# A change to a kernel

A Trainium2 kernel in raw Bass. Each change is traced through the code before it is run; then its result is given, and at the end why.

## The inputs

From the reference program:

~~~python
D_MODEL = 1024
BATCH = 1
SEQ = 512
DEPTH = 2
MEM_LEN = 256
D_FF = 2816
D_CONV = 512
CONV_WIDTH = 31
D_SGU = 512
SGU_GROUPS = 4
SGU_CHUNK = 128
SGU_GROUP_DIM = D_SGU // SGU_GROUPS
NSA_HEADS = 8
NSA_KV_GROUPS = 2
NSA_HEADS_PER_GROUP = NSA_HEADS // NSA_KV_GROUPS
NSA_HEAD_DIM = 64
CMP_LEN = 32
CMP_STRIDE = 16
SEL_BLOCK = 64
TOP_N = 16
WINDOW = 512
Q_BLOCK = 128
X_HEADS = 4
X_HEAD_DIM = 128
N_BRANCHES = 3
NEG_INF = -1e30
FORCE_SCORE = 1e4
EPS = 1e-6
COLS_CONV = 2 * D_CONV
COLS_SGU = 2 * D_SGU
COLS_Q = NSA_HEADS * NSA_HEAD_DIM
COLS_KV = 3 * 2 * NSA_KV_GROUPS * NSA_HEAD_DIM
COLS_NSA_GATE = NSA_HEADS * 3
COLS_MERGE = N_BRANCHES * D_MODEL
IN_COLS = COLS_CONV + COLS_SGU + COLS_Q + COLS_KV + COLS_NSA_GATE + COLS_MERGE
SPLITS = [COLS_CONV,
          COLS_CONV + COLS_SGU,
          COLS_CONV + COLS_SGU + COLS_Q,
          COLS_CONV + COLS_SGU + COLS_Q + COLS_KV,
          COLS_CONV + COLS_SGU + COLS_Q + COLS_KV + COLS_NSA_GATE]
~~~

The reference program's inputs, by name, type and shape:

~~~text
x: float32 [1, 512, 1024]
mem: float32 [1, 256, 1024]
norm_ffn1: float32 [2, 1024]
ffn1_wi: float32 [2, 1024, 5632]
ffn1_wo: float32 [2, 2816, 1024]
norm_mix: float32 [2, 1024]
w_in: float32 [2, 1024, 6424]
conv_w: float32 [2, 31, 512]
conv_b: float32 [2, 512]
conv_ln_g: float32 [2, 512]
conv_ln_b: float32 [2, 512]
conv_out: float32 [2, 512, 1024]
sgu_norm: float32 [2, 512]
sgu_ws: float32 [2, 4, 128, 128]
sgu_b: float32 [2, 4, 128]
sgu_out: float32 [2, 512, 1024]
nsa_q_norm: float32 [2, 64]
nsa_k_norm: float32 [2, 3, 64]
cmp_pe: float32 [2, 2, 32, 64]
cmp_w1: float32 [2, 2, 2048, 64]
cmp_w2: float32 [2, 2, 64, 64]
nsa_out: float32 [2, 512, 1024]
w_out: float32 [2, 1024, 1024]
norm_xattn: float32 [2, 1024]
mem_norm: float32 [2, 1024]
xq: float32 [2, 1024, 512]
xkv: float32 [2, 1024, 1024]
xq_norm: float32 [2, 128]
xk_norm: float32 [2, 128]
xo: float32 [2, 512, 1024]
norm_ffn2: float32 [2, 1024]
ffn2_wi: float32 [2, 1024, 5632]
ffn2_wo: float32 [2, 2816, 1024]
~~~

## The kernel

This version passes the check below. Parts that the changes do not touch are left out, as marked.

~~~python
from contextlib import ExitStack
import concourse.bass as bass
from concourse import mybir
F32 = mybir.dt.float32
F32R = mybir.dt.float32r
BF16 = mybir.dt.bfloat16
ALU = mybir.AluOpType
ACT = mybir.ActivationFunctionType
AX_X = mybir.AxisListType.X
P = 128
EPS = 1e-6
NEG = -1e30
def trunk(nc, x, mem, norm_ffn1, ffn1_wi, ffn1_wo, norm_mix, w_in, conv_w, conv_b, conv_ln_g,
          conv_ln_b, conv_out, sgu_norm, sgu_ws, sgu_b, sgu_out, nsa_q_norm, nsa_k_norm, cmp_pe,
          cmp_w1, cmp_w2, nsa_out, w_out, norm_xattn, mem_norm, xq, xkv, xq_norm, xk_norm, xo,
          norm_ffn2, ffn2_wi, ffn2_wo, out):
    _, T, D = x.shape
    L = norm_ffn1.shape[0]
    M = mem.shape[1]
    F = ffn1_wo.shape[1]
    CONV_W, DC = conv_w.shape[1:]
    GROUPS, CHUNK = sgu_b.shape[1:]
    DS = sgu_norm.shape[1]
    DH = nsa_q_norm.shape[1]
    XDH = xq_norm.shape[1]
    CMP_LEN = cmp_pe.shape[2]
    HEADS = nsa_out.shape[1] // DH
    KVG = 2
    CMP_STRIDE = CMP_LEN // 2
    NCMP = (T - CMP_LEN) // CMP_STRIDE + 1
    assert T == 512 and D == 1024 and DC == 512 and DS == 512 and CHUNK == P and GROUPS == 4
    assert DH == 64 and HEADS == 8 and XDH == P and M == 256 and F % P == 0 and NCMP == 31
    KD = D // P
    KB = DC // P
    TT = T // P
    FT = F // P
    C_SGU, C_Q = 2 * DC, 2 * DC + 2 * DS
    C_KV = C_Q + HEADS * DH
    C_NG = C_KV + 6 * KVG * DH
    C_MG = C_NG + 3 * HEADS
    PAIRS = HEADS // KVG
    NG = 3 * HEADS
    slope = [2.0 ** (-8.0 * (h + 1) / HEADS) for h in range(HEADS)]
    CH = [8, 8, FT - 16]
    FFN = 2 * FT + 3 * KD
    U_MIX = FFN
    U_CONV = U_MIX
    U_KV = U_CONV + 8
    U_Q0 = U_KV + 6
    U_SGU = U_Q0 + 1
    U_Q1 = U_SGU + 8
    U_NG = U_Q1 + 1
    U_QP2 = U_NG + 2
    U_G = U_QP2 + 2
    U_XK = U_G + 48
    U_WO = U_XK + 4
    U_XQ = U_WO + 8
    U_XV = U_XQ + 4
    U_XO = U_XV + 4
    U_F2 = U_XO + 4
    U = U_F2 + FFN
    assert U % 4 == 0
    ctx = ExitStack()
    with ctx:
        def sb(name, shape, dt=F32):
            return ctx.enter_context(nc.sbuf_tensor(name, shape, dt))
        raw = sb("raw", [P, 2, KD, P])
        wH = sb("wH", [P, 4, KD, P], F32R)
        wL = sb("wL", [P, 4, KD, P], F32R)
        xT = sb("xT", [P, KD, T])
        gxH = sb("gxH", [P, KD, T], F32R)
        gxL = sb("gxL", [P, KD, T], F32R)
        hH = sb("hH", [P, 8, T], F32R)
        hL = sb("hL", [P, 8, T], F32R)
        big = sb("big", [P, 8 * T])
        convb = sb("convb", [P, 4 * (T + CONV_W - 1) + 4 * T])
        qT = sb("qT", [P, 4, T])
        kT = sb("kT", [P, 2, T])
        VW = DH + 1
        vtok = sb("vtok", [P, 4, 4 * VW])
        prob = sb("prob", [P, 6 * T])
        pc = sb("pc", [P, 2, KVG, TT, 32])
# ... lines 83 to 89 stand in the diff
        xden = sb("xden", [P, 2, TT])
        rstd = sb("rstd", [P, T])
        rv = sb("rv", [P, T])
        sacc = sb("sacc", [P, T])
        sq = sb("sq", [P, 2, T])
        tb = sb("tb", [P, 2, T])
        tab = sb("tab", [P, T])
        wsT = sb("wsT", [P, 4, P])
        wsn = sb("wsn", [P, 4, P])
        bbc = sb("bbc", [P, 4, P])
        gbc = sb("gbc", [P, DS])
        rsN = sb("rsN", [P, TT])
        vss = sb("vss", [P, TT])
        ident = sb("ident", [P, P])
        ones = sb("ones", [P, P])
        bdon = sb("bdon", [P, P])
        tri = sb("tri", [P, P])
        tabc = sb("tabc", [P, 4, NCMP])
        valid = sb("valid", [P, 4])
        eps = sb("eps", [P, 1])
        w2 = sb("w2", [P, 1, DH])
        hc = sb("hc", [P, 2, 32])
        kcn = sb("kcn", [P, P])
        vcs = sb("vcs", [32, KVG, VW])
        gates = sb("gates", [P, TT, 3 * HEADS])
        nb = sb("nb", [P, 2, 2, KVG])
        dn = sb("dn", [P, 2, 2, KVG])
        wv = sb("wv", [P, 2, 2, KVG])
        nbc = sb("nbc", [P, KVG, TT])
        wc = sb("wc", [P, KVG, TT])
        g8 = sb("g8", [P, PAIRS + 1])
        islope = sb("islope", [P, PAIRS])
        mst = sb("mst", [P, 2])
        exp_table = sb("exp_table", [P, 1])
        NP_ROWS = 94
        NPAR = NP_ROWS + 4 * CONV_W
        pall = sb("pall", [P, L + 1, NP_ROWS])
        cwt = sb("cwt", [P, P])
        par = sb("par", [P, NPAR])
        TP = T + CONV_W - 1
        cin = convb[:, 0:4 * TP].rearrange("p (j t) -> p j t", j=4)
        cacc = convb[:, 4 * TP:4 * TP + 4 * T].rearrange("p (j t) -> p j t", j=4)
        HL = CMP_LEN // 2
        w1 = [t.rearrange("p (j e) -> p j e", j=HL) for t in (big[:, 0:2 * T], prob[:, 0:2 * T])]
        kvx = [t.rearrange("p (g t) -> p g t", g=KVG)
               for t in (big[:, 2 * T:4 * T], prob[:, 4 * T:6 * T])]
        blk = [big[:, (4 + 2 * i) * T:(4 + 2 * i) * T + CMP_LEN * NCMP]
               .rearrange("p (j g n) -> p j g n", j=HL, g=KVG) for i in range(2)]
        uG = big[:, 0:4 * T].rearrange("p (j t) -> p j t", j=4)
        vG = big[:, 4 * T:8 * T].rearrange("p (a c) -> p a c", a=TT)
        mrg = big[:, :].rearrange("p (j t) -> p j t", j=8)
        xnat = big[:, :].rearrange("p (a d) -> p a d", a=TT)
        sil, sr, hb = tmp3[:, 0, :], tmp3[:, 1, :], tmp3[:, 2, :]
        memn = att[:, :, :, :].rearrange("p a b t -> p (a b t)").rearrange("p (a d) -> p a d", a=2)
        memH = gxH[:, 0:4, :].rearrange("p a t -> p (a t)").rearrange("p (k m) -> p k m", k=KD)
        memL = gxL[:, 0:4, :].rearrange("p a t -> p (a t)").rearrange("p (k m) -> p k m", k=KD)
        kx = kT[:, :, :].rearrange("p a t -> p (a t)").rearrange("p (h m) -> p h m", h=4)
        vx = vtok[:, :, :].rearrange("p a b -> p (a b)")[:, 0:8 * XDH]\
            .rearrange("p (a h c) -> p a h c", a=2, h=4)
        xP = prob[:, 0:4 * T].rearrange("p (i c m) -> p i c m", i=2, c=TT)
        xpt = big[:, :].rearrange("p (h a t) -> p h a t", h=4, a=2)
        vt = vtok[:, :, :].rearrange("p a (g c) -> p a g c", g=4)
        pt = sq
        def merged_tile(h, gx, k):
            return (h if k < 4 else gx)[:, k, :]
        def xnorm_tile(h, k):
            return h[:, (k + 4) % KD, :]
        ctab = convb[:, 0:4 * P].rearrange("p (a c) -> p a c", a=4)
        G_F1, G_MIX, G_X, G_MEM, G_F2 = 0, 8, 16, 24, 32
        P_CB, P_LG, P_LB, P_SG = 40, 44, 48, 52
        P_XQ, P_XK, P_NQ, P_NK, P_PE, P_CW = 56, 57, 58, 59, 62, NP_ROWS
        def col(c, rows=slice(0, P)):
            return par[rows, c:c + 1]
        pg = ctx.enter_context(nc.psum_tensor("pg", [P, 4, T], F32))
        pA = ctx.enter_context(nc.psum_tensor("pA", [P, 4, T], F32))
# ... lines 165 to 170 stand in the diff
        RING = 2
        def pair_col(s):
            return s // TT, COLS[s % TT]
        def probs(s):
            w = T if s % 2 == 0 else T // 2
            at = 0 if s % 2 == 0 else 4 * T
            return prob[:, at:at + 4 * w].rearrange("p (b e n) -> p b e n", b=2, e=KVG)
        def entries(s):
            c = COLS[s % TT]
            return [(b, k) for b in range(2) for k in range(c + 1)] + [(2, 0)]
        def groups(s):
            n = len(entries(s))
            return [entries(s)[i:i + 2] for i in range(0, n, 2)]
        EXTRA = {3: "q2", 4: "mean", 6: "var", 10: "q3"}
        EXTRA_AT = {3: 4, 4: 4, 6: 5, 10: 3}
        order, seq = ["q1"], []
        for i in range(1, NS + 1):
            for g in range(len(groups(i - 1))):
                order.append((i - 1, g))
                seq.append((i - 1, g))
            if i in EXTRA:
                order.append(EXTRA[i])
        TURN_AT = {2: (0, 3), 3: (0, 3, 6), 4: (0, 3, 6, 11), 5: (0, 3, 6, 10, 12)}
        VALUE_AT = {2: {8: (0, 1)}, 3: {8: (0, 1), 11: (2,)}, 4: {8: (0, 1), 16: (2, 3)},
                    5: {8: (0, 1), 14: (2, 3), 17: (4,)}}
        STEP = {key: n for n, key in enumerate(order)}
        GRP = {key: n for n, key in enumerate(seq)}
        NSTEP, NGRP = len(STEP), len(GRP)
        def last_group(s):
            return s, len(groups(s)) - 1
        slots = []
        for i in range(NS):
            if i == 0:
                slots.append("c0")
            slots += [(i, 0), (i, 1)]
            if i % TT == TT - 1 and i // TT + 1 < PAIRS:
                slots.append(f"c{i // TT + 1}")
        SLOT = {key: n for n, key in enumerate(slots)}
        NSC = len(SLOT)
        def gate_unit(n):
            return U_G + (n if n < 2 else 2 * n - 1)
        def branch_unit_of(n):
            return U_G + (2 * n + 2 if n < 23 else 47)
        def rows_of(u):
            if U_NG <= u < U_QP2:
                return 4
            if U_G <= u < U_XK and u in [branch_unit_of(n) for n in range(24)]:
                return 4
            return KD
        XSTEP = {key: n for n, key in enumerate(
            [("z", 0), ("z", 1), (0, 0), (0, 1), ("z", 2), (1, 0), (1, 1), ("z", 3),
             (2, 0), (2, 1), (3, 0), (3, 1)])}
        def mm_index(n):
            return n if n < 6 else {12: 6, 13: 7, 15: 8}[n]
        rises = {}
        def sig(name, per_layer, lead=0):
            rises[name] = (per_layer, lead)
            return ctx.enter_context(nc.semaphore(name))
        def risen(s, layer, n):
            per_layer, lead = rises[s.name]
            return layer * per_layer + (lead + n)
        landed = [sig(f"landed{i}", 32 * (U // 2)) for i in range(2)]
        split_h = sig("split_h", U)
        split_l = sig("split_l", U, 2)
        unit_mm = sig("unit_mm", U, 4)
        evac = sig("evac", U, 8)
        gx_h = sig("gx_h", 4 * KD)
        gx_l = sig("gx_l", 4 * KD)
        sq_done = sig("sq_done", 4 * KD)
        sq_used = sig("sq_used", 4 * KD, 2)
        stat_in = sig("stat_in", NSTAT - 1)
# ... lines 242 to 304 left out
        xst_out = sig("xst_out", len(XSTEP))
        x_rt = sig("x_rt", 4)
        x_b = sig("x_b", 4)
# ... lines 308 to 344 left out
        def _(sp):
            def k_rows(w):
                return w.rearrange("(k p) c -> p k c", p=P)
            def unit(l, u, i, src, kt=KD):
                s = u % 2
                sp.wait_ge(split_l, risen(split_l, l, u - 1 + 4 * i))
                half = kt // 2
                for h in (1, 0):
                    sp.dma_start(raw[:, s, h * half:(h + 1) * half, :], src(h, half))\
                        .then_inc(landed[s], 16)
            def cols_of(w, c0):
                def src(h, half):
                    return k_rows(w)[:, h * half:(h + 1) * half, c0:c0 + P]
                return src
            def at_col(w, c0, width=P):
                def src(h, half):
                    return k_rows(w)[:, h * half:(h + 1) * half, bass.ds(c0, width)]
                return src
            def param_loads():
# ... lines 364 to 370 left out
                for half in range(2):
                    cols = slice(half * DH, (half + 1) * DH)
                    for g, at in ((nsa_q_norm.rearrange("l (a c) -> a l c", a=1), P_NQ),
                                  (nsa_k_norm.rearrange("l a c -> a l c"), P_NK),
                                  (cmp_pe.rearrange("l i (a b) c -> i b a l c", b=2)[0, half], P_PE),
                                  (cmp_pe.rearrange("l i (a b) c -> i b a l c", b=2)[1, half], P_PE + HL)):
                        n = g.shape[0]
                        sp.dma_start(ctab[at:at + n, 0:L, cols], g).then_inc(pro_par, 16)
            def small_loads(l):
# ... lines 380 to 388 left out
                for half in range(2):
                    r = slice(half * DH, (half + 1) * DH)
                    for i in range(2):
                        rows = cmp_w1[l][i].rearrange("(j b d) e -> b d j e", b=2, d=DH)
                        load_small(w1[i][r, :, :], rows[half])
                    load_small(w2[r, 0, :], cmp_w2[l][half])
# ... lines 395 to 424 left out
            for l in range(L):
# ... lines 426 to 433 left out
                def pair_cols(j):
                    def src(h, half):
# ... lines 436 to 443 left out
                def row_tiles(w, c0, i):
                    def src(h, half):
# ... lines 446 to 504 left out
                def two_tiles(w, m):
                    def src(h, half):
                        return k_rows(w)[:, :, (m + h) * P:(m + h + 1) * P]
                    return src
                for i in range(4):
                    wide(U_XV + i, row_tiles(xkv[l], 4 * XDH, i))
# ... lines 511 to 523 left out
        def _(pool):
# ... lines 525 to 568 left out
            for l in range(L):
                lows(l, 0, U_KV)
                k, o, term = 0, cacc[:, CT, :], wsn[:, :, :].rearrange("p g t -> p (g t)")
                for u in range(U_KV, U_XK):
# ... lines 573 to 575 left out
                    for _ in range(0 if u < U_KV + 2 else 1 if u < U_G else 2):
# ... lines 577 to 579 left out
                        if k == 0:
                            pool.tensor_scalar(o, cin[:, CT, 0:T], w, col(P_CB + CT), ALU.mult,
                                               ALU.add)
                        else:
                            pool.tensor_scalar(term, cin[:, CT, k:k + T], w, 0.0, ALU.mult,
                                               ALU.add)
                            pool.drain()
                            pool.tensor_tensor(o, o, term, ALU.add)
# ... lines 588 to 594 left out
        def _(pe):
# ... lines 596 to 640 left out
            def stat(l, s, weights, n=T):
                pe.wait_ge(stat_in, risen(stat_in, l, s + 1 if s < 6 else s))
                mm(pO[:, 0:n], weights[:, :], sacc[:, 0:n], start=True, stop=True)\
# ... lines 644 to 671 left out
            def ffn(l, u, f, n_norm, s_norm):
                ft = 0
                for ch, n in enumerate(CH):
# ... lines 675 to 691 left out
                    for m in range(KD):
                        unit(l, u + m, 0, n, lambda k: hH[:, k, :], lambda k: hL[:, k, :],
                             before=hid if m == 0 else None)
                        if l == 0 and f == 0 and ch == 0 and m == 0:
                            pe.wait_ge(pro_par, 16 * (10 + 8))
                            for j in range(L):
                                last = turn(pT[:, j * P:j * P + NP_ROWS],
# ... lines 699 to 714 left out
            turn(pT[:, 0:KD], ctab[0:KD, 0, :], KD).then_inc(gain_tr, 1)
# ... lines 716 to 719 left out
            for l in range(L):
                ffn(l, 0, 0, 0, 0)
                def v_rows(n):
                    pe.wait_ge(t_free, risen(t_free, l, n + 1))
                    pe.wait_ge(evac, risen(evac, l, U_KV + 4 + 2 * n))
                    for a in range(TT):
                        last = turn(pT[:, a * P:(a + 1) * P], tb[:, n, a * P:(a + 1) * P])
# ... lines 727 to 732 left out
                for g in range(GROUPS):
                    last = turn(pT[:, g * P:(g + 1) * P], wsn[:, g, :])
# ... lines 735 to 738 left out
                for a in range(TT):
                    last = turn(pO[:, a:a + 1], rstd[0:1, a * P:(a + 1) * P], 1)
# ... lines 741 to 779 left out
                def gates_turned():
                    pe.wait_ge(t_free, risen(t_free, l, 3))
                    pe.wait_ge(ng_sig, risen(ng_sig, l, 1))
                    for a in range(TT):
                        last = turn(pT[:, a * P:(a + 1) * P], hb[:, a * P:(a + 1) * P])
                    last.then_inc(ng_tr, 1)
                def mixed(c):
# ... lines 787 to 791 left out
                    for g in range(GROUPS):
                        last = mm(pO[:, g * P:(g + 1) * P], vG[:, c, g * P:(g + 1) * P],
# ... lines 794 to 817 left out
                def t_bank(key):
# ... lines 819 to 823 left out
                    return pT
# ... lines 825 to 840 left out
                def values(s, g):
# ... lines 842 to 852 left out
                    for x, (b, k) in enumerate(groups(s)[g]):
                        for e in range(KVG):
                            at = slice((2 * x + e) * P, (2 * x + e + 1) * P)
                            o = pO[e * DH:(e + 1) * DH, c * P:(c + 1) * P]
# ... lines 857 to 951 left out
                def x_bank(key):
# ... lines 953 to 955 left out
                    return pT
# ... lines 957 to 1078 left out
        def _(act):
# ... lines 1080 to 1099 left out
            def norm(l, n, gain, dst, u0, late=False, lead=0, held=False):
                def high(k):
# ... lines 1102 to 1107 left out
                    copy(dst(k), xT[:, k, :], scale=col(gain + k)).then_inc(gx_h, 1)
# ... lines 1109 to 1130 left out
            def root(l, s, dst, scale, n=T):
                act.wait_ge(stat_mm, risen(stat_mm, l, mm_index(s) + 1))
                act.activation(dst[:, 0:n], pO[:, 0:n], ACT.Sqrt, bias=eps[:, 0:1],
                               scale=scale).then_inc(stat_rt, 1)
# ... lines 1135 to 1166 left out
            def first_high(k):
                act.wait_ge(pro_tr, k + 1)
                copy(gxH[:, k, :], first_bank(k), scale=col(G_F1 + k)).then_inc(gx_h, 1)
# ... lines 1170 to 1193 left out
            for l in range(L):
# ... lines 1195 to 1230 left out
                for a in range(TT):
# ... lines 1232 to 1235 left out
                    act.activation(vG[:, a, :], pg[:, (U_SGU + a) % 4, :], ACT.Gelu_apprx_tanh,
                                   scale=rsN[:, a:a + 1]).then_inc(evac, 1)
                ahead(l, U_SGU + 4)
                for j in range(4, 8):
                    if j > 4:
                        ahead(l, U_SGU + j)
                    if j == 4:
# ... lines 1243 to 1248 left out
                        act.activation(vss[:, :], vss[:, :], ACT.Sqrt, bias=eps[:, 0:1],
                                       scale=1.0 / DS).then_inc(v_sum, 1)
# ... lines 1251 to 1256 left out
                def merge_gate(n):
                    t = tb[:, n % 2, :]
                    act.wait_ge(evac, risen(evac, l, gate_unit(n) + 1))
                    act.activation(t, t, ACT.Tanh, scale=0.5).then_inc(mg_sig, 1)
                def exps_c(j):
                    act.wait_ge(c_nb, risen(c_nb, l, j + 1))
                    for e in range(KVG):
                        t = pc[:, j % 2, e, :, 0:NCMP]
                        last = act.activation(t, t, ACT.Exp, scale=slope[j + 4 * e])
                    last.then_inc(c_exp, 1)
                def exps(s, b):
# ... lines 1268 to 1270 left out
                    for e in range(KVG):
                        t = probs(s)[:, b, e, 0:n]
                        act.activation(t, t, ACT.Exp, bias=nb[:, s % 2, b, e:e + 1], scale=-1.0,
                                       accum_out=dn[:, s % 2, b, e:e + 1])
                    act.drain().then_inc(p_exp, 1)
                def weighted(s):
                    n = (pair_col(s)[1] + 1) * P
                    act.wait_ge(wt_in, risen(wt_in, l, s + 1))
                    for b in range(2 if s < NS // 2 else 1):
                        for e in range(KVG):
                            t = probs(s)[:, b, e, 0:n]
                            last = copy(t, t, scale=wv[:, s % 2, b, e:e + 1])
                    last.then_inc(p_in, 1)
                def turned_out(s, g):
# ... lines 1285 to 1290 left out
                    copy(pt[0:rows, n % RING, 0:m], pT[0:rows, 0:m]).then_inc(st_out, 1)
                def pair_high(j):
# ... lines 1293 to 1296 left out
                    copy(hH[:, BR["C"] + j, :], pO).then_inc(c_h, 1)
# ... lines 1298 to 1301 left out
                act.activation(hb, sr, ACT.Tanh, scale=0.5).then_inc(ng_sig, 1)
# ... lines 1303 to 1307 left out
                act.activation(rv[:, :], rv[:, :], ACT.Sqrt).then_inc(mid_rt, 1)
                act.activation(exp_table[:, :], eps[:, 0:1], ACT.Exp)
# ... lines 1310 to 1316 left out
                for i in range(1, NS + 1):
                    n = len(groups(i - 1))
                    if i == 5:
                        act.wait_ge(pv, risen(pv, l, GRP[last_group(3)] + 1))
                        copy(qT[:, 0, :], pO).then_inc(o_st, 1)
# ... lines 1322 to 1342 left out
                    ahead(l, gate_unit(i + 1))
                    for g in range(2, min(n, 4)):
                        turned_out(i - 1, g)
                    if i < NS:
                        exps(i, 1)
                    if i == 8:
                        conv_high(2)
                    for g in range(4, n):
                        turned_out(i - 1, g)
                    if i < NS:
                        weighted(i)
                    merge_gate(i)
                    if i in (3, 6, 10):
                        act.wait_ge(st_out, risen(st_out, l, STEP[EXTRA[i]] + 1))
                        act.activation(rv[:, :], rv[:, :], ACT.Sqrt).then_inc(mid_rt, 1)
                    if i == 7:
                        for k in range(KB):
                            act.wait_ge(ln_sc, risen(ln_sc, l, k + 1))
                            act.activation(cacc[:, k, :], cacc[:, k, :], ACT.Silu,
                                           bias=col(P_LB + k), scale=col(P_LG + k))
                        act.drain()
                    if i == 8:
                        conv_high(3)
                def merged_high(m):
                    if m == 4:
                        act.wait_ge(unit_mm, risen(unit_mm, l, gate_unit(23) + 1))
                    act.wait_ge(m_in, risen(m_in, l, m + 1))
                    copy(merged_tile(hH, gxH, m), mrg[:, m, :]).then_inc(m_h, 1)
                for m in range(8):
                    if m == 0:
                        pair_high(3)
                    ahead(l, branch_unit_of(NS + m))
                    if NS + 1 + m < 24:
                        merge_gate(NS + 1 + m)
                    if 1 <= m <= 4:
                        merged_high(m - 1)
                    if NS + 2 + m < 24:
                        ahead(l, gate_unit(NS + 2 + m))
                    if m == 3:
                        act.wait_ge(memld, risen(memld, l, 16))
                        for a in range(2):
                            act.activation(sq[:, :, :].rearrange("p a t -> p (a t)"),
                                           memn[:, a, :], ACT.Square, accum_out=mst[:, a:a + 1])
                            act.drain()
                        act.activation(mst[:, :], mst[:, :], ACT.Sqrt, bias=eps[:, 0:1],
                                       scale=1.0 / D).then_inc(mem_st, 1)
                    if m == 6:
                        act.wait_ge(unit_mm, risen(unit_mm, l, gate_unit(23) + 1))
                        for i in range(4):
                            act.wait_ge(mem_tr, risen(mem_tr, l, i + 1))
                            for k in range(2):
                                kk = 2 * i + k
                                last = copy(memH[:, kk, :], pA[:, i, k * M:(k + 1) * M],
                                            scale=col(G_MEM + kk))
                            last.then_inc(mem_h, 1)
                for m in range(4, 6):
                    merged_high(m)
                for h in range(4):
                    ahead(l, U_XK + h)
                    if h == 1:
                        merged_high(6)
                        merged_high(7)
                root(l, 12, rv, 1.0 / XDH)
                ahead(l, U_WO)
                root(l, 13, rv, 1.0 / XDH)
                norm(l, 2, G_X, lambda k: xnorm_tile(hH, k), U_WO, lead=1,
                     held=True)
                def x_square(h):
                    act.wait_ge(evac, risen(evac, l, U_XQ + h + 1))
                    if h >= 2:
                        act.wait_ge(xst_mm, risen(xst_mm, l, XSTEP["z", h - 2] + 1))
# ... lines 1414 to 1420 stand in the diff
                        act.wait_ge(xst_mm, risen(xst_mm, l, XSTEP[h - 2, 1] + 1))
                    for c in range(TT):
                        act.activation(xP[:, h % 2, c, :], pS[:, c // 2, c % 2 * M:(c % 2 + 1) * M],
                                       ACT.Exp, bias=xb[:, h, c:c + 1], scale=xsc[:, h, c:c + 1],
                                       accum_out=xden[:, h % 2, c:c + 1])
                    act.drain().then_inc(x_exp, 1)
                def x_turned_out(h, a):
                    act.wait_ge(xst_mm, risen(xst_mm, l, XSTEP[h, a] + 1))
                    copy(xpt[:, h, a, :], pT).then_inc(xst_out, 1)
                def x_rows(a):
                    if a == 0:
                        act.wait_ge(xv_mm, risen(xv_mm, l, 1))
                    else:
                        act.wait_ge(unit_mm, risen(unit_mm, l, U_XV + 4))
                    copy(vx[:, a, :, :], pg[:, (U_XV + a) % 4, :]
                         .rearrange("p (h c) -> p h c", h=4)).then_inc(evac, (1, 3)[a])
                def x_high(h):
                    act.wait_ge(xpv, risen(xpv, l, h + 1))
                    copy(hH[:, h, :], xpo[h % 2]).then_inc(xo_h, 1)
                x_square(0)
                ahead(l, U_XQ + 1)
                x_root(0)
                x_exps(0)
                x_square(1)
                ahead(l, U_XQ + 2)
                x_root(1)
                x_turned_out(0, 0)
                x_exps(1)
                x_turned_out(0, 1)
                x_square(2)
                ahead(l, U_XQ + 3)
                x_root(2)
                x_turned_out(1, 0)
                x_exps(2)
                x_turned_out(1, 1)
                x_square(3)
                ahead(l, U_XV)
                x_root(3)
                x_turned_out(2, 0)
                x_exps(3)
                ahead(l, U_XV + 1)
                x_turned_out(2, 1)
                ahead(l, U_XV + 2)
                ahead(l, U_XV + 3)
                x_turned_out(3, 0)
                x_rows(0)
                x_rows(1)
                x_turned_out(3, 1)
                x_high(0)
                x_high(1)
                ahead(l, U_XO)
                x_high(2)
                x_high(3)
                ahead(l, U_XO + 1)
                ahead(l, U_XO + 2)
                norm(l, 3, G_F2, gx_tile, U_XO, True)
                ahead(l, U_F2)
                root(l, 15, rstd, 1.0 / D)
                act.wait_ge(par_in, risen(par_in, l, 2))
                ffn(l, U_F2, (4, G_F1, gx_tile) if l < L - 1 else None, 1)
            for a in range(TT):
                if FIN[a] is fin_act:
                    act.wait_ge(fin_tr, a + 1)
                    copy(xnat[:, a, T:2 * T], pg[:, a, :]).then_inc(fin_act, 1)
        @block.vector
        def _(dve):
            TTt, TS, STT = dve.tensor_tensor, dve.tensor_scalar, dve.scalar_tensor_tensor
            def ready(l, u, i=0):
                dve.wait_ge(unit_mm, risen(unit_mm, l, u + 1 + 4 * i))
                return pg[:, u % 4, :]
            def scaled(dst, l, u, by=None):
                bank = ready(l, u)
                return TTt(dst, bank, rstd[:, :] if by is None else by, ALU.mult).then_inc(evac, 1)
            def stat_given(s):
                dve.drain().then_inc(stat_in, 1)
            def root_of(l, s, dst, n=T):
                dve.wait_ge(stat_rt, risen(stat_rt, l, mm_index(s) + 1))
                dve.reciprocal(dst[:, 0:n], dst[:, 0:n])
                dve.drain()
            def norm(l, n, dH, dL, gain, update, late=False, held=False):
                def low(k):
                    dve.wait_ge(gx_h, risen(gx_h, l, KD * n + k + 1))
                    STT(dL(k), xT[:, k, :], col(gain + k), dH(k).bitcast(F32),
                        ALU.mult, ALU.subtract).then_inc(gx_l, 1)
                def add(k):
# ... lines 1506 to 1510 left out
                    else:
                        TTt(sacc[:, :], sacc[:, :], sq[:, k % 2, :], ALU.add).then_inc(sq_used, 1)
                for k in range(KD):
# ... lines 1514 to 1516 left out
                    if k >= 2 and not late:
                        add(k - 2)
                for k in range(4 if held else KD - 1, KD):
                    low(k)
                for k in range(0 if late else KD - 2, KD):
                    add(k)
# ... lines 1523 to 1527 left out
            def residual(l, u, by):
                def update(k):
                    bank = ready(l, u + k)
                    STT(xT[:, k, :], bank, by, xT[:, k, :], ALU.mult, ALU.add).then_inc(evac, 1)
                return update
            def ffn(l, u, f, last_norm):
                ft = 0
                for ch, n in enumerate(CH):
                    with dve.Fori(0, n // 2) as i:
                        for c in range(2):
                            hid = f * FT + ft + c + 1 + 2 * i
                            bank = ready(l, u + 2 * c, i)
                            TTt(tb[:, 0, :], bank, rstd[:, :], ALU.mult).then_inc(evac, 1)
                            dve.wait_ge(silu, risen(silu, l, hid))
                            TTt(sr, ffn_sil, rstd[:, :], ALU.mult)
                            dve.drain()
                            bank = ready(l, u + 2 * c + 1, i)
                            TTt(ffn_hid, bank, sr, ALU.mult).then_inc(evac, 1)
# ... lines 1546 to 1548 left out
                            TTt(hL[:, slot, :].rearrange(flat), ffn_hid,
# ... lines 1550 to 1554 left out
                    else:
                        for m in range(KD):
                            residual(l, u, 0.5)(m)
                            if l == 0 and f == 0 and ch == 0 and m == 0:
                                dve.wait_ge(par_tr, 1)
                                dve.tensor_copy(par[:, KD:NP_ROWS], pT[:, KD:NP_ROWS])\
                                    .then_inc(par_in, 1)
                                for j in range(1, L):
                                    dve.tensor_copy(pall[:, j, :], pT[:, j * P:j * P + NP_ROWS])
# ... lines 1564 to 1576 left out
            dve.tensor_copy(par[:, G_F1:G_F1 + KD], pT[:, 0:KD])
            dve.drain().then_inc(gain_in, 1)
            dve.sem_inc(evac, risen(evac, 0, 0) - 3)
            for k in range(KD):
                dve.wait_ge(gx_h, k + 1)
                STT(gxL[:, k, :], first_bank(k), col(G_F1 + k), gxH[:, k, :].bitcast(F32),
                    ALU.mult, ALU.subtract).then_inc(gx_l, 1)
            for k in range(KD):
# ... lines 1585 to 1588 left out
                else:
                    TTt(sacc[:, :], sacc[:, :], sq[:, k % 2, :], ALU.add).then_inc(sq_used, 1)
            stat_given(None)
            def gains():
                TS(g8[:, 0:PAIRS], islope[:, :], col(P_NQ), None, ALU.mult)
                TS(g8[:, PAIRS:PAIRS + 1], col(P_XQ), col(P_XK), float(XDH) ** -0.5, ALU.mult,
                   ALU.mult)
# ... lines 1596 to 1600 left out
            for l in range(L):
# ... lines 1602 to 1607 left out
                def squares(src, n=T):
                    dve.drain()
                    TTt(sacc[:, 0:n], src, src, ALU.mult)
                    stat_given(None)
                def normed(l, s, x_, g, n=T):
                    root_of(l, s, rv, n)
                    return STT(x_, x_, g, rv[:, 0:n], ALU.mult, ALU.mult)
# ... lines 1615 to 1617 left out
                def conv(count, last_held=False):
                    while count and any(taps[j] < CONV_W for j in inputs):
                        for j in [j for j in inputs if taps[j] < CONV_W][:2]:
# ... lines 1621 to 1630 left out
                            if k == 0:
                                TS(to, cin[:, j, 0:T], w, col(P_CB + j), ALU.mult, ALU.add)
                            else:
                                STT(to, cin[:, j, k:k + T], w, o, ALU.mult, ALU.add)
# ... lines 1635 to 1640 left out
                def conv_input(j):
                    dve.wait_ge(conv_sig, risen(conv_sig, l, j + 1))
                    TTt(cin[:, j, CONV_W - 1:TP], tb[:, 0, :], sil, ALU.mult)
# ... lines 1644 to 1649 left out
                for j in range(4):
                    scaled(tb[:, 0, :], l, U_CONV + 2 * j)
                    if j == 0:
                        dve.wait_ge(ws_tr, risen(ws_tr, l, 1))
                        TTt(wsT[:, :, :], pT[:, :].rearrange("p (g t) -> p g t", g=4),
                            bass.AP(tensor=tri[:, :].tensor, offset=tri[:, :].offset,
                                    ap=[tri[:, :].ap[0], [0, 4], [1, P]]), ALU.mult)\
# ... lines 1657 to 1663 left out
                dve.tensor_copy(rsN[:, :], pO[:, 0:TT]).then_inc(rs_in, 1)
# ... lines 1665 to 1669 left out
                def v_copied(n):
                    dve.wait_ge(v_tr, risen(v_tr, l, n + 1))
                    dve.tensor_copy(vt[:, :, 2 * n:2 * n + 2, 0:DH],
                                    pT.rearrange("p (a g c) -> p a g c", a=4, g=2))\
# ... lines 1674 to 1684 left out
                for i in range(2):
                    for g in range(KVG):
# ... lines 1687 to 1692 left out
                        last = TTt(blk[i][:, :, g, :], src, pe_, ALU.add)
# ... lines 1694 to 1710 left out
                for j in range(4, 8):
# ... lines 1712 to 1716 left out
                    if j == 5:
                        dve.wait_ge(v_sum, risen(v_sum, l, 1))
                        dve.reciprocal(vss[:, :], vss[:, :])
                        dve.drain()
                        for a in range(TT):
                            STT(vG[:, a, :], vG[:, a, :], vss[:, a:a + 1], gbc[:, :], ALU.mult,
                                ALU.mult)
# ... lines 1724 to 1732 left out
                TTt(sr, sr, hb, ALU.add).then_inc(ng_in, 1)
                def mixed(c):
                    dve.wait_ge(sg_mm, risen(sg_mm, l, c + 1))
                    t = (sil, sq[:, 1, :])[c % 2]
                    TTt(t, pO, bbc[:, :, :].rearrange("p g t -> p (g t)"), ALU.add)
                    dve.drain()
                    uc = uG[:, :, c * P:(c + 1) * P]
                    TTt(uc, uc, t.rearrange("p (g t) -> p g t", g=4), ALU.mult)\
                        .then_inc(sg_out, 1)
                def maxes_c(j):
# ... lines 1743 to 1746 left out
                    for e in range(KVG):
                        src = pS[:, e, 0:P].rearrange("p (c n) -> p c n", c=TT)
                        last = TTt(t[:, e, :, :], src[:, :, 0:NCMP], tabc[:, :, :], ALU.add)
# ... lines 1750 to 1757 left out
                    TTt(t, t, m, ALU.add).then_inc(c_nb, 1)
                def weigh_c(j):
                    t = pc[:, j % 2, :, :, 0:NCMP].rearrange("p e c n -> p (e c) n")
                    dve.wait_ge(c_exp, risen(c_exp, l, j + 1))
                    dve.tensor_reduce(wc[:, :, :].rearrange("p e c -> p (e c)"), t, AX_X, ALU.add)
                    dve.drain()
                    dve.reciprocal(wc[:, :, :], wc[:, :, :])
# ... lines 1765 to 1768 left out
                    TTt(wc[:, :, :], wc[:, :, :], g, ALU.mult)
# ... lines 1770 to 1773 left out
                    TTt(t, t, w, ALU.mult).then_inc(c_in, 1)
                def maxes(s, b):
# ... lines 1776 to 1782 left out
                    for e in range(KVG):
                        last = dve.tensor_tensor_reduce(
                            probs(s)[:, b, e, 0:n], pS[:, e, 0:n], tab[:, T - n:T],
                            -slope[j + 4 * e], 3.0e38, ALU.add, ALU.min,
                            nb[:, s % 2, b, e:e + 1])
                    last.then_inc(s_out, 1)
                def weigh(s):
                    j, c = pair_col(s)
                    dve.wait_ge(p_exp, risen(p_exp, l, 2 * s + 2))
                    dve.reciprocal(wv[:, s % 2, :, :], dn[:, s % 2, :, :])
# ... lines 1793 to 1796 left out
                    TTt(wv[:, s % 2, :, :], wv[:, s % 2, :, :], g, ALU.mult).then_inc(wt_in, 1)
                    if s >= NS // 2:
                        dve.drain()
                        for e in range(KVG):
                            t = probs(s)[:, 1, e, 0:(c + 1) * P]
                            last = TS(t, t, wv[:, s % 2, 1, e:e + 1], None, ALU.mult)
# ... lines 1803 to 1805 left out
                def branch(n):
# ... lines 1807 to 1810 left out
                    STT(t, tb[:, n % 2, :], 1.0, bank, ALU.add, ALU.mult).then_inc(evac, 1)
# ... lines 1812 to 1814 left out
                    last = TTt(mrg[:, m, :], mrg[:, m, :], t, ALU.add)
                    if n >= 16:
                        last.then_inc(m_in, 1)
                def low(name, first, part=range(KB)):
                    src = uG if name == "B" else cacc
                    for k in part:
                        dve.wait_ge(br_h, risen(br_h, l, first + k + 1))
                        TTt(hL[:, BR[name] + k, :], src[:, k, :],
                            hH[:, BR[name] + k, :].bitcast(F32), ALU.subtract).then_inc(br_l, 1)
                def pair_low(j):
                    dve.wait_ge(c_h, risen(c_h, l, j + 1))
                    TTt(hL[:, BR["C"] + j, :], qT[:, 0, :] if j == 0 else pO,
                        hH[:, BR["C"] + j, :].bitcast(F32), ALU.subtract).then_inc(c_l, 1)
                def middle_out(key):
                    dve.wait_ge(st_mm, risen(st_mm, l, STEP[key] + 1))
                    if key == "mean":
                        last = TS(sil, pT, -1.0 / DC, None, ALU.mult)
                    else:
                        last = TS(rv[:, :], pT, 1.0 / (DC if key == "var" else DH), EPS, ALU.mult,
                                  ALU.add)
# ... lines 1835 to 1841 left out
                TS(gates[:, :, :], pT[:, :].rearrange("p (a c) -> p a c", a=4)[:, :, 0:NG], 0.5,
                   0.5, ALU.mult, ALU.add)
                dve.drain()
                cmp0 = gates[:, 0, 0:NG:3]
                TS(cmp0, cmp0, valid[:, 0:1], None, ALU.mult).then_inc(t_free, 1)
# ... lines 1847 to 1858 left out
                def late_pair(j):
                    dve.wait_ge(mid_rt, risen(mid_rt, l, {1: 1, 2: 2, 3: 4}[j]))
                    dve.reciprocal(rv[:, :], rv[:, :])
                    dve.drain()
                    STT(qT[:, j, :], qT[:, j, :], g8[:, j:j + 1], rv[:, :], ALU.mult, ALU.mult)
                    dve.drain().then_inc(q_ok, 1)
                def centred(k):
                    TTt(cacc[:, k, :], cacc[:, k, :], sil, ALU.add)
                def squared(k):
                    dve.drain()
                    TTt(sacc[:, :] if k == 0 else hb, cacc[:, k, :], cacc[:, k, :], ALU.mult)
                    dve.drain()
                    if k:
                        TTt(sacc[:, :], sacc[:, :], hb, ALU.add)
                for i in range(1, NS + 1):
# ... lines 1874 to 1888 left out
                    if i == 7:
                        dve.wait_ge(mid_rt, risen(mid_rt, l, 3))
                        dve.reciprocal(rv[:, :], rv[:, :])
                        dve.drain()
                        for k in range(KB):
                            TTt(cacc[:, k, :], cacc[:, k, :], rv[:, :], ALU.mult)\
# ... lines 1895 to 1926 left out
                        late_pair(1)
                    if i == 4:
                        late_pair(2)
                    if i == 3:
                        conv(KB * CONV_W)
                        dve.wait_ge(conv_in, risen(conv_in, l, 1))
                        TTt(sacc[:, :], cacc[:, 0, :], cacc[:, 1, :], ALU.add)
                        dve.drain()
                        for k in (2, 3):
                            TTt(sacc[:, :], sacc[:, :], cacc[:, k, :], ALU.add)
                            dve.drain()
                        stat_given(None)
                    if i == 5:
                        squared(0)
                        squared(1)
                    if i == 9:
                        squares(qT[:, 3, :])
                    if i == 10:
                        late_pair(3)
                def merged_low(m):
                    dve.wait_ge(m_h, risen(m_h, l, m + 1))
                    TTt(merged_tile(hL, gxL, m), mrg[:, m, :],
                        merged_tile(hH, gxH, m).bitcast(F32), ALU.subtract).then_inc(m_l, 1)
                def memory_low(i):
                    bank = pA[:, i, :]
                    dve.wait_ge(mem_h, risen(mem_h, l, i + 1))
                    for k in range(2):
                        kk = 2 * i + k
                        last = STT(memL[:, kk, :], bank[:, k * M:(k + 1) * M], col(G_MEM + kk),
                                   memH[:, kk, :].bitcast(F32), ALU.mult, ALU.subtract)
                    last.then_inc(mem_l, 1)
                pair_low(3)
                for m in range(8):
                    if NS + 1 + m < 24:
                        gate(NS + 1 + m)
                    if m == 7:
                        for i in range(4):
                            memory_low(i)
                    branch(NS + m)
                    if m == 4:
                        for k in range(4):
                            merged_low(k)
                    if m == 4:
                        dve.wait_ge(mem_st, risen(mem_st, l, 1))
                        dve.reciprocal(mst[:, :], mst[:, :])
                        dve.drain()
                        for a in range(2):
                            last = TS(memn[:, a, :], memn[:, a, :], mst[:, a:a + 1], None, ALU.mult)
                        last.then_inc(mem_sc, 1)
                for h in range(4):
                    bank = ready(l, U_XK + h)
                    dve.tensor_copy(kx[:, h, :], bank[:, 0:M]).then_inc(evac, 1)
                    if h == 1:
                        squares(kT[:, 0, :])
                    if h == 2:
                        merged_low(4)
                for m in range(5, 8):
                    merged_low(m)
                normed(l, 12, kT[:, 0, :], g8[:, PAIRS:PAIRS + 1])
                dve.drain().then_inc(xk_ok, 1)
                squares(kT[:, 1, :])
                normed(l, 13, kT[:, 1, :], g8[:, PAIRS:PAIRS + 1])
                dve.drain().then_inc(xk_ok, 1)
                norm(l, 2, lambda k: xnorm_tile(hH, k), lambda k: xnorm_tile(hL, k), G_X,
                     residual(l, U_WO, 0.5), held=True)
                def x_query(h):
                    bank = ready(l, U_XQ + h)
                    dve.tensor_copy(qT[:, h, :], bank).then_inc(evac, 1)
                def x_mean(h):
                    dve.wait_ge(xst_mm, risen(xst_mm, l, XSTEP["z", h] + 1))
# ... lines 1997 to 2014 stand in the diff
                    dve.reciprocal(d, d)
                    dve.drain()
                    for c in range(TT):
                        t = xP[:, h % 2, c, :]
                        last = TS(t, t, d[:, c:c + 1], None, ALU.mult)
                    last.then_inc(x_p, 1)
                def x_low(h):
                    dve.wait_ge(xo_h, risen(xo_h, l, h + 1))
                    TTt(hL[:, h, :], xpo[h % 2], hH[:, h, :].bitcast(F32), ALU.subtract)\
                        .then_inc(xo_l, 1)
                x_query(0)
                x_mean(0)
                x_max(0)
                x_query(1)
                x_weigh(0)
                x_mean(1)
                x_max(1)
                x_query(2)
                x_weigh(1)
                x_mean(2)
                x_max(2)
                x_query(3)
                x_weigh(2)
                x_mean(3)
                x_max(3)
                x_weigh(3)
                for h in range(4):
                    x_low(h)
                def xo_update(k):
                    if k < 4:
                        dve.wait_ge(xo_mm, risen(xo_mm, l, k + 1))
                    else:
                        dve.wait_ge(unit_mm, risen(unit_mm, l, U_XO + k - 3))
                    TTt(xT[:, k, :], pg[:, (U_XO + k) % 4, :], xT[:, k, :], ALU.add)\
                        .then_inc(xo_ev if k < 4 else evac, 1)
                norm(l, 3, gx_high, gx_low, G_F2, xo_update, True)
                root_of(l, 15, rstd)
                par_of(l + 1)
                ffn(l, U_F2, 1, (4, gx_high, gx_low, G_F1) if l < L - 1 else None)
                dve.drain()
            for a in range(TT):
                if FIN[a] is fin_dve:
                    dve.wait_ge(fin_tr, a + 1)
                    dve.tensor_copy(xnat[:, a, T:2 * T], pg[:, a, :]).then_inc(fin_dve, 1)
_INS = ['x', 'mem', 'norm_ffn1', 'ffn1_wi', 'ffn1_wo', 'norm_mix', 'w_in', 'conv_w', 'conv_b',
        'conv_ln_g', 'conv_ln_b', 'conv_out', 'sgu_norm', 'sgu_ws', 'sgu_b', 'sgu_out',
        'nsa_q_norm', 'nsa_k_norm', 'cmp_pe', 'cmp_w1', 'cmp_w2', 'nsa_out', 'w_out', 'norm_xattn',
        'mem_norm', 'xq', 'xkv', 'xq_norm', 'xk_norm', 'xo', 'norm_ffn2', 'ffn2_wi', 'ffn2_wo']
def kernel(**inputs):
    import numpy as np
    import concourse.bacc as bacc
    from concourse.bass_utils import run_bass_kernel_spmd
    nc = bacc.Bacc("TRN2", target_bir_lowering=False, num_devices=1,
                   dynamic_dma_scratch_size=1024)
    arrays, args = {}, []
    for name in _INS:
        a = np.ascontiguousarray(inputs[name])
        arrays[f"in_{name}"] = a
        args.append(nc.dram_tensor(f"in_{name}", a.shape, mybir.dt.from_np(a.dtype),
                                   kind="ExternalInput").ap())
    shape = arrays["in_x"].shape
    args.append(nc.dram_tensor("out_y", shape, F32, kind="ExternalOutput").ap())
    trunk(nc, *args)
    r = run_bass_kernel_spmd(nc, [arrays], core_ids=[0])
    return r.results[0]["out_y"]
~~~

## The check

Each version is built for the chip and then run in the instruction-level simulator with its race detector on. The run must end, and the outputs must be finite and agree with the reference within bounds. A version can fail by a data race, a semaphore race, a deadlock, NaN or inf, wrong values, a read of memory that it has not written, or a refusal by the build. The simulator fills memory that was never written with NaN and refuses most reads of bytes that still belong to an earlier tile.

## Change 1, to the kernel above

~~~diff
--- before.py
+++ after.py
@@ -83,7 +83,6 @@
         att = prob[:, 0:4 * T].rearrange("p (a b t) -> p a b t", a=2, b=2)
         kvc = att[:, 1, :, :]
         tmp3 = sb("tmp3", [P, 3, T])
-        xnm = sb("xnm", [P, 4, TT])
         xvar = sb("xvar", [P, TT])
         xsc = sb("xsc", [P, 4, TT])
         xb = sb("xb", [P, 4, TT])
@@ -165,6 +164,8 @@
         pS, pT, pO = pA[:, 0:2, :], pA[:, 2, :], pA[:, 3, :]
         ffn_sil, ffn_hid = pA[:, 0, :], pA[:, 1, :]
         xpo = (pO, pA[:, 0, :])
+        x_var, x_sqr, x_neg = [pO[:, 16 * i:16 * i + 16].rearrange("p (h c) -> p h c", h=4)
+                               for i in range(3)]
         NSTAT = 16
         COLS = (3, 0, 2, 1)
         NS = PAIRS * TT
@@ -1414,7 +1415,10 @@
                     act.activation(sq[:, h % 2, :], qT[:, h, :], ACT.Square).then_inc(x_sq, 1)
                 def x_root(h):
                     act.wait_ge(xst_out, risen(xst_out, l, XSTEP["z", h] + 1))
-                    act.activation(xsc[:, h, :], xsc[:, h, :], ACT.Sqrt).then_inc(x_rt, 1)
+                    act.activation(xsc[:, h, :], x_var[:, h, :], ACT.Ln)
+                    act.drain()
+                    act.activation(xsc[:, h, :], xsc[:, h, :], ACT.Exp, scale=-0.5)\
+                        .then_inc(x_rt, 1)
                 def x_exps(h):
                     act.wait_ge(x_b, risen(x_b, l, h + 1))
                     if h >= 2:
@@ -1997,18 +2001,22 @@
                     if h == 0:
                         TS(xvar[:, :], pT[:, 0:4], EPS / D, EPS * EPS, ALU.mult, ALU.add)
                         dve.drain()
-                    STT(xsc[:, h, :], pT[:, 4:8], 1.0 / XDH, xvar[:, :], ALU.mult, ALU.add)\
+                    STT(x_var[:, h, :], pT[:, 4:8], 1.0 / XDH, xvar[:, :], ALU.mult, ALU.add)\
                         .then_inc(xst_out, 1)
                 def x_max(h):
                     dve.wait_ge(xs_mm, risen(xs_mm, l, h + 1))
                     for half in range(2):
-                        dve.tensor_reduce(xnm[:, h, 2 * half:2 * half + 2],
+                        dve.tensor_reduce(x_neg[:, h, 2 * half:2 * half + 2],
                                           pS[:, half, :].rearrange("p (c m) -> p c m", c=2),
                                           AX_X, ALU.max, negate=True)
                     dve.wait_ge(x_rt, risen(x_rt, l, h + 1))
-                    dve.reciprocal(xsc[:, h, :], xsc[:, h, :])
+                    TTt(x_sqr[:, h, :], x_var[:, h, :], xsc[:, h, :], ALU.mult)
                     dve.drain()
-                    TTt(xb[:, h, :], xnm[:, h, :], xsc[:, h, :], ALU.mult).then_inc(x_b, 1)
+                    STT(x_sqr[:, h, :], x_sqr[:, h, :], -0.5, xsc[:, h, :], ALU.mult, ALU.mult)
+                    dve.drain()
+                    STT(xsc[:, h, :], x_sqr[:, h, :], 1.5, xsc[:, h, :], ALU.add, ALU.mult)
+                    dve.drain()
+                    TTt(xb[:, h, :], x_neg[:, h, :], xsc[:, h, :], ALU.mult).then_inc(x_b, 1)
                 def x_weigh(h):
                     d = xden[:, h % 2, :]
                     dve.wait_ge(x_exp, risen(x_exp, l, h + 1))
~~~

### Trace

1. The diff, hunk by hunk.
 - Hunk 1 removes the SBUF tensor `xnm` [P, 4, 4].
 - Hunk 2 adds three views of `pO`, which is `pA[:, 3, :]`: `x_var` in columns 0 to 15, `x_sqr` in 16 to 31 and `x_neg` in 32 to 47. All three lie in one 2 KiB PSUM bank.
 - Hunk 3 changes ScalarE's `x_root`. Sqrt on SBUF `xsc` becomes Ln from `x_var` into `xsc`, a drain, then Exp with scale -0.5 and the `x_rt` increment.
 - Hunk 4 changes VectorE's `x_mean`, which now writes `x_var`. `x_max` now writes `x_neg`, and after `x_rt` it replaces the reciprocal with three steps through `x_sqr`, then forms `xb`. No semaphore count changes.

2. Removed name. `xnm` was written and read in `x_max`, and both places now use `x_neg`. The four heads select columns 4h to 4h+3 inside each view: head 0 of `x_neg` is columns 32 to 35 and head 3 is 44 to 47. Halves 0 and 1 write two columns each, so all four are written before the final TTt. SBUF shrinks by 64 bytes per partition. No unwritten read here.

3. Operand legality. A VectorE instruction may take at most one tensor input from PSUM; the Trainium skill's PSUM page states that a second is read as zeros.
 - `x_mean`: `pT[:, 4:8]` is PSUM, `xvar` is SBUF.
 - First refinement op: `x_var` PSUM, `xsc` SBUF.
 - Second and third: `x_sqr` PSUM, `xsc` SBUF.
 - Last: `x_neg` PSUM, `xsc` SBUF.
 Each has one PSUM tensor input, outputs are fp32, and all operands start at partition 0. These are legal.

4. Arithmetic. With v the variance and y = exp(-0.5 ln v), the ops give v·y, then -0.5·v·y², then (1.5 - 0.5·v·y²)·y. That is one Newton step for 1/sqrt(v). For v = 4 and y = 0.5 the values are 2, -0.5, 0.5, which is the fixed point. v is positive because `xvar` includes EPS·EPS plus a scaled sum of squares. `xb` remains minus the maximum times the scale. A drain stands between each dependent pair, and the Ln-to-Exp pair has one too. Values are sound if accesses are ordered.

5. Could TensorE overwrite `pO` while the views are live? `stat` writes `pO`, and statistic 13 is read by `root(l, 13, ...)`. VectorE's `normed` waits for that root through `stat_rt` long before `x_mean(0)`. Statistic 15 follows the norm after the output projection. The attention value product goes to `xpo[0]`, which is `pO`, for heads 0 and 2. It needs `vx`, filled by `x_rows(0)`. On ScalarE, `x_rows(0)` comes after `x_exps(3)`, which waits `x_b` for head 3, incremented by the final TTt that reads `x_neg`. The TensorE lines are left out, but the product's data dependence puts it after the last view read. TensorE is not the problem.

6. Can ScalarE and VectorE be in this bank at once? For head 0, `x_mean(0)` ends with `STT(x_var[:, h, :], ...)` and `.then_inc(xst_out, 1)`. That releases ScalarE, whose next line is `act.activation(xsc[:, h, :], x_var[:, h, :], ACT.Ln)`, a read of bank 3 of `pA`. VectorE goes straight on to `x_max(0)`: `dve.wait_ge(xs_mm, risen(xs_mm, l, h + 1))`, then two `tensor_reduce` writing `x_neg[:, 0, 0:2]` and `x_neg[:, 0, 2:4]`. Those are writes to the same bank on the same 128 partitions. The wait that would follow ScalarE, `dve.wait_ge(x_rt, ...)`, stands after both reductions. Columns differ (0 to 3 against 32 to 35), so bytes do not overlap, but the bank does.

7. Does `xs_mm` supply the missing order? It is the score product's completion, and its incrementing lines are left out. The scores need queries, keys and free `pS` banks. For head 0 nothing printed makes them depend on `x_root(0)`. For head 1 the banks are freed by `x_exp` of head 0, and ScalarE's list is `x_root(0)`, `x_exps(0)`, `x_square(1)`, `ahead`, `x_root(1)`. So the freeing event precedes `x_root(1)` and gives no order after it. For head 3 the same holds: `x_exps(2)` is before `x_root(3)`. The only printed `x_rt` wait is the one placed after the reductions. Every head leaves the Ln read and the reductions unordered.

8. Was this pair harmless before? Previously the Sqrt read and wrote SBUF `xsc`, while the reductions read `pS` and wrote SBUF `xnm`; no shared PSUM bank arose between them. The exposure comes from moving both buffers. The PSUM page says any pairing of ScalarE read and VectorE write on one bank and quadrant raises a collision, disjoint columns included. The windows are close: the Ln becomes ready on the same `xst_out` increment after which VectorE starts two reductions of 512 elements each.

9. Remaining `pO` pairs. After `x_rt`, VectorE's refinement touches `pO` only when the Ln has finished, since ScalarE drains and then runs Exp. ScalarE's next Ln waits for `x_mean(h + 1)`, later in VectorE's order, and `x_exps` reads `pS` and SBUF only. Those pairs close. `x_high` reads `xpo` after `xpv`, also later.

10. Weighing. Values, operand rules, lifetimes against TensorE and semaphore counts hold. One fault stands: for each head, ScalarE's Ln read of `x_var` and VectorE's reduction writes to `x_neg` share a PSUM bank with nothing between them. The forecast is a PSUM bank conflict, first at head 0 of layer 0's cross attention. The remaining doubt is whether an omitted TensorE wait orders the scores after the root, or whether the detector counts disjoint columns.

Verdict before the run: it fails with a data race (chance of passing: 17 in 100).

### Result

The version failed with a data race.

~~~text
PsumBankConflict: PSUM bank conflict (core 0): Activation READ(pA) and the earlier DVE WRITE(pA) both use PSUM bank 7, partitions 0-31, and nothing orders them: the earlier instruction is DVE instruction #728 and engine Activation is only synchronized with DVE instructions through #726.
Prior Instruction I-18596 : DVE TensorReduce out=[dt.float32@pA_set+1570:[[2048, 128], [1, 2]]] in=[dt.float32@pA_set+512:[[2048, 128], [256, 2], [1, 256]]] op=AluOpType.max axis=AxisListType.X negate=True 
Current Instruction I-15245 : ACT Activation wait:S[xst_out]>=1 out=[dt.float32@xsc_set:[[16, 128], [1, 4]]] in=[dt.float32@pA_set+1536:[[2048, 128], [1, 4]], 0, 1, 0] func=ActivationFunctionType.Ln 
~~~

## Trying a fix

Steps 6 and 7 found it. Offset 1536 is the Ln's `x_var`; 1570 is head 0's second `x_neg` reduction, DVE #728, while `xst_out` covers only #726. A repair must put the reductions behind the Ln; the existing `x_rt` wait does so for every head when moved up.

~~~diff
--- before.py
+++ after.py
@@ -2006,9 +2006,9 @@
                 def x_max(h):
                     dve.wait_ge(xs_mm, risen(xs_mm, l, h + 1))
+                    dve.wait_ge(x_rt, risen(x_rt, l, h + 1))
                     for half in range(2):
                         dve.tensor_reduce(x_neg[:, h, 2 * half:2 * half + 2],
                                           pS[:, half, :].rearrange("p (c m) -> p c m", c=2),
                                           AX_X, ALU.max, negate=True)
-                    dve.wait_ge(x_rt, risen(x_rt, l, h + 1))
                     TTt(x_sqr[:, h, :], x_var[:, h, :], xsc[:, h, :], ALU.mult)
                     dve.drain()
~~~

`x_rt` rises after the Ln has drained, so both reductions follow that read; the next Ln waits for `x_mean(h + 1)`, later in VectorE's order. No count changes. The reductions signal nothing that `x_root` needs, so the earlier wait adds no cycle. Remaining risk lies in the left-out TensorE waits around `pO` and in the accuracy of Ln, Exp and the Newton step; passing is likely. Chance of passing: 87 in 100.

The patched version passed the check.

The run confirms that `x_rt`, moved ahead of the reductions, cures the fault; the patched version was not run on a chip. "must put the reductions behind the Ln" is too strong: keeping `x_neg` in SBUF or another free bank would also part the two accesses. The patch keeps the change's views but gives up the reductions' overlap with `x_root`, its Exp included. The forecast names TensorE's `pO` waits as left out.

## Why change 1 failed

The deciding rule is on the Trainium skill's PSUM page: two engines may not use one bank and quadrant at once, even at disjoint columns. Before the change, Sqrt worked on SBUF `xsc` and the maxima went to SBUF `xnm`, so this pair shared no bank. A chip would be exposed too: the page measures a collision error, and colliding reads mostly get wrong data. That was not run for this kernel.

The trace in hindsight. The forecast was right, and step 6 decided it. The message settles both doubts of step 10 for head 0: disjoint columns count, and nothing orders the second reduction before or after the Ln. Step 7 rested on left-out lines for how `xs_mm` rises, and step 5 on left-out TensorE lines for the value product. The later heads' conflicts in the failing version were not shown by a run; the patched version orders every head by the same wait. The trace named no second fault, and the passing run showed none.

To carry over. When data is moved from SBUF into PSUM, check that every two accesses by different engines to one bank and quadrant are ordered, reads included, even where their columns are disjoint. Look especially at what the producer reads or writes there after its signalling increment and before its next wait on the consumer.
